# A change to a kernel

A Trainium2 kernel in raw Bass. Each change is traced through the code before it is run; then its result is given, and at the end why.

## The inputs

From the reference program:

~~~python
D_MODEL = 1024
BATCH = 1
SEQ = 512
DEPTH = 2
N_MIXERS = 2
HEAD_DIM = 64
N_HEADS = D_MODEL // HEAD_DIM
FOX_HEADS = N_HEADS
DSA_Q_HEADS = N_HEADS
DSA_KV_HEADS = 4
GROUP = DSA_Q_HEADS // DSA_KV_HEADS
IDX_HEADS = 8
IDX_DIM = 64
TOPK_MAX = 256
Q_BLOCK = 128
D_FF = 2816
CONV_WIDTH = 3
EPS = 1e-6
FORGET_BIAS = 3.0
N_FOX_LAYERS = (DEPTH + 1) // 2
N_DSA_LAYERS = DEPTH // 2
FOX_IN = 3 * FOX_HEADS * HEAD_DIM + FOX_HEADS
DSA_QW = DSA_Q_HEADS * HEAD_DIM
DSA_KVW = DSA_KV_HEADS * HEAD_DIM
DSA_SPLITS = [DSA_QW, DSA_QW + DSA_KVW, DSA_QW + 2 * DSA_KVW,
              DSA_QW + 2 * DSA_KVW + IDX_HEADS * IDX_DIM,
              DSA_QW + 2 * DSA_KVW + IDX_HEADS * IDX_DIM + IDX_DIM]
DSA_IN = DSA_SPLITS[-1] + IDX_HEADS
kernel_name = 'hybrid_fox_dsa_convffn'
_drawn_inputs = setup_inputs
def setup_inputs(seed: int = 0) -> dict:
    key = jax.random.key(seed)
    ks = jax.random.split(key, 24)
    f32 = jnp.float32
    def dense(k, shape, fan_in, mult=1.0):
        return jax.random.normal(k, shape, f32) * (mult * fan_in ** -0.5)
    def gain(k, shape):
        return 1.0 + 0.02 * jax.random.normal(k, shape, f32)
    return {
        'x': jax.random.normal(ks[0], (BATCH, SEQ, D_MODEL), f32),
        'c': jax.random.normal(ks[1], (BATCH, D_MODEL), f32),
        'w_ada': dense(ks[2], (DEPTH, D_MODEL, 6 * D_MODEL), D_MODEL, 0.5),
        'b_ada': 0.01 * jax.random.normal(ks[3], (DEPTH, 6 * D_MODEL), f32),
        'g_norm_mix': gain(ks[4], (DEPTH, D_MODEL)),
        'g_norm_ffn': gain(ks[5], (DEPTH, D_MODEL)),
        'fox_w_in': dense(ks[6], (N_FOX_LAYERS, D_MODEL, FOX_IN), D_MODEL),
        'fox_b_f': FORGET_BIAS + 0.1 * jax.random.normal(ks[7], (N_FOX_LAYERS, FOX_HEADS), f32),
        'fox_g_q': gain(ks[8], (N_FOX_LAYERS, HEAD_DIM)),
        'fox_g_k': gain(ks[9], (N_FOX_LAYERS, HEAD_DIM)),
        'fox_w_out': dense(ks[10], (N_FOX_LAYERS, FOX_HEADS * HEAD_DIM, D_MODEL), FOX_HEADS * HEAD_DIM),
        'dsa_w_in': dense(ks[11], (N_DSA_LAYERS, D_MODEL, DSA_IN), D_MODEL),
        'dsa_g_q': gain(ks[12], (N_DSA_LAYERS, HEAD_DIM)),
        'dsa_g_k': gain(ks[13], (N_DSA_LAYERS, HEAD_DIM)),
        'dsa_g_kidx': gain(ks[14], (N_DSA_LAYERS, IDX_DIM)),
        'dsa_w_out': dense(ks[15], (N_DSA_LAYERS, DSA_QW, D_MODEL), DSA_QW),
        'ffn_w_up': dense(ks[16], (DEPTH, D_MODEL, 2 * D_FF), D_MODEL),
        'ffn_conv_w': dense(ks[17], (DEPTH, CONV_WIDTH, D_FF), CONV_WIDTH),
        'ffn_conv_b': 0.01 * jax.random.normal(ks[18], (DEPTH, D_FF), f32),
        'ffn_w_down': dense(ks[19], (DEPTH, D_FF, D_MODEL), D_FF),
    }
def setup_inputs(seed=0):
    import zlib
    import numpy as np
    out = dict(_drawn_inputs(seed))
    spreads = {}
    factors = {'g_norm_ffn': 3.821,
     'fox_b_f': 28.328,
     'fox_g_q': 7.79,
     'fox_g_k': 6.145,
     'dsa_g_q': 33.493,
     'dsa_g_k': 31.774,
     'dsa_g_kidx': 10.534,
     'ffn_conv_b': 5.371}
    for name, (base, spread) in spreads.items():
        noise = np.random.default_rng([zlib.crc32(name.encode()), seed]).standard_normal(out[name].shape)
        drawn = base * np.exp(spread * noise) if base else spread * noise
        out[name] = __import__('jax').numpy.asarray(drawn.astype(out[name].dtype))
    for name, factor in factors.items():
        out[name] = (out[name] * factor).astype(out[name].dtype)
    return out
~~~

## The kernel

This version passes the check below. Parts that the changes do not touch are left out, as marked.

~~~python
from contextlib import ExitStack
import concourse.bass as bass
from concourse import mybir
F32 = mybir.dt.float32
F32R = mybir.dt.float32r
ALU = mybir.AluOpType
ACT = mybir.ActivationFunctionType
AX_X = mybir.AxisListType.X
ds = bass.ds
P = 128
D = 1024
L = 512
FT = D // P
TT = L // P
HD = 64
NH = D // HD
# ... lines 17 to 24 left out
C_ID, C_CAUSAL, C_BLOCK, C_EVEN, C_ODD, C_HEAD, C_ONE, C_EPS, C_N = 0, 128, 256, 258, 259, 260, 276, 277, 278
FOX_IN, FOX_OUT, FOX_UP, FOX_DOWN = 0, 12, 16, 38
DSA_IDX, DSA_K, DSA_Q, DSA_V, DSA_OUT, DSA_UP, DSA_DOWN = 49, 51, 52, 56, 57, 61, 83
LOADS = 94
UNIT = 1024
V_CONVW, V_CONVB, V_GMIX, V_GFFN, V_ROWS = 0, 66, 88, 96, 104
V_BADA, V_C = 0, 96
G_FOXQ, G_FOXK, G_DSAQ, G_DSAK, G_KIDX, G_BF, G_ROWS = 0, 1, 2, 3, 4, 5, 6
GAIN = [0, 16]
def two_layers(nc, x, c, w_ada, b_ada, g_norm_mix, g_norm_ffn, fox_w_in, fox_b_f, fox_g_q, fox_g_k,
# ... lines 35 to 37 left out
    with ctx:
        def sem(name):
            return ctx.enter_context(nc.semaphore(name))
        def sems(name, n):
            return [sem(f"{name}{i}") for i in range(n)]
        def sb(name, shape, dt=F32, stack=ctx):
            return stack.enter_context(nc.sbuf_tensor(name, shape, dt))
        xT = sb("xT", [P, FT, L])
        hh = sb("hh", [P, FT, L], F32R)
        hl = sb("hl", [P, FT, L], F32R)
# ... lines 48 to 50 left out
        ada_raw = sb("ada_raw", [P, 2, D])
        ada_acc = sb("ada_acc", [P, D])
        nt = sb("nt", [P, 4, L])
        rbs = sb("rbs", [P, L])
        cst = sb("cst", [P, C_N])
        ident_r = sb("ident_r", [P, P], F32R)
        causal_r = sb("causal_r", [P, P], F32R)
        vec = sb("vec", [P, 4, P])
        csil = sb("csil", [P, FT])
        mod = sb("mod", [P, 12, FT])
# ... lines 61 to 67 stand in the diff
        nmax = sb("nmax", [P, 16])
        rowsum = sb("rowsum", [P, 16])
        rrec = sb("rrec", [P, 16])
        widx = sb("widx", [P, TT * IH])
        top8 = sb("top8", [P, 3, 8])
        ident = cst[:, C_ID:C_ID + P]
        with ExitStack() as att:
            qk = sb("qk", [P, 16, L], stack=att)
# ... lines 76 to 92 left out
                smh1 = sb("smh1", [P, FT, 136], F32R, stack=proj)
                sml1 = sb("sml1", [P, FT, 136], F32R, stack=proj)
# ... lines 95 to 101 left out
                v0 = sb("v0", [P, TT, D], stack=fox)
# ... lines 103 to 112 left out
        with ExitStack() as ends:
            xtok = sb("xtok", [P, TT, D], stack=ends)
            vrows = sb("vrows", [P, 4, P], stack=ends)
        with ExitStack() as ends2:
# ... lines 117 to 128 stand in the diff
        vecT_ready, vec_done, csil_done = sem("vecT_ready"), sem("vec_done"), sem("csil_done")
        cst_done, xT_ready = sem("cst_done"), sem("xT_ready")
        x_done = sems("x_done", 5)
        sq_ready = sem("sq_ready")
        sq_added = sem("sq_added")
        ms_ready = sem("ms_ready")
        nD = sem("nD")
        nA = sem("nA")
        rms_ready = sem("rms_ready")
        t_ready, hf_ready, h_ready = sem("t_ready"), sem("hf_ready"), sem("h_ready")
        mul_ready = sem("mul_ready")
        sm_in, sm_hi, sm_ready = sems("sm_in", 2), sems("sm_hi", 2), sems("sm_ready", 2)
        tile_ready = sems("tile_ready", 2)
        kidx_ready = sem("kidx_ready")
        taken = sems("taken", 2)
        hsq_ready = sems("hsq_ready", 2)
        hms_ready = sems("hms_ready", 2)
        hD, hA = sems("hD", 2), sems("hA", 2)
        hrs_ready = sems("hrs_ready", 2)
# ... lines 148 to 150 left out
        f_ready, f_act, f_dve = sem("f_ready"), sem("f_act"), sem("f_dve")
# ... lines 152 to 161 left out
        a_ready, g_ready = sems("a_ready", 2), sems("g_ready", 2)
        tap2, tap1, conv_done, silu_done = sems("tap2_", 2), sems("tap1_", 2), sems("conv_done", 2), sems("silu_done", 2)
# ... lines 164 to 175 left out
        def _(sp):
            def load(n, slot, src, first=False):
                if not first:
                    sp.wait_ge(w_split, 2 * n - 2)
                dst = raw[:, slot, :]
                sp.dma_start(dst.rearrange("p (k c) -> p k c", k=src.shape[1]), src).then_inc(raw_in[slot], 16)
            def load_cols(n, slot, w, col, first=False):
# ... lines 183 to 234 stand in the diff
                load_rows(down, down % 2, ffn_w_down[l], 0)
                with sp.Fori(0, 5) as i:
# ... lines 237 to 257 left out
        def _(pool):
# ... lines 259 to 285 left out
            split_loads(FOX_OUT + 2, DSA_OUT + 1)
            split_heads(1)
# ... lines 288 to 301 stand in the diff
                        pe.wait_ge(w_split, 2 * load_e + u + 1)
                    cols = slice(c * P, (c + 1) * P)
                    for k in range(4):
                        mm = mm3(dst, a[:, k, cols], b[:, k, cols], hh[:, 4 * u + k, :], hl[:, 4 * u + k, :],
# ... lines 306 to 311 stand in the diff
                for m in order:
                    if before:
                        before(m)
                    for u in range(2):
# ... lines 316 to 318 left out
                        xa, xb = xs(u)
                        mm = mm3(bank[m][:], wh[:, s, m * P:(m + 1) * P], wl[:, s, m * P:(m + 1) * P], xa, xb,
# ... lines 321 to 325 left out
            def ada(q):
                pe.wait_ge(ada_used, 8 * q + 8)
                for m in range(FT):
                    mm = pe.matmul(ADA[:, m:m + 1], ada_acc[:, m * P:(m + 1) * P], cst[:, C_ONE:C_ONE + 1], start=True, stop=True)
                mm.then_inc(ada_sum, 1)
            def norm(n):
                pe.wait_ge(sq_added, (FT - 1) * n + FT - 1)
# ... lines 333 to 346 stand in the diff
            def spread(l, te):
                pe.wait_ge(hrs_ready[l], te + 1)
                pe.wait_ge(normed[l], te)
                for j in range(TT):
                    mm = pe.transpose(RB[:, j * P:(j + 1) * P], rbs[:, j * P:(j + 1) * P], ident)
                mm.then_inc(hrb_ready[l], 1)
            def v_load(l, load, load_e, emptied):
                for u in range(2):
                    a, b = unit_cols(load, u)
                    pe.wait_ge(w_split, 2 * load_e + u + 1)
                    for t in range(TT):
                        if u == 0:
                            pe.wait_ge(taken[l], emptied(t))
                        tok = slice(t * P, (t + 1) * P)
                        for k in range(4):
                            kk = 4 * u + k
                            mm = mm3(bank[t][:, 0:256], hh[:, kk, tok], hl[:, kk, tok], a[:, k, :], b[:, k, :],
                                     start=(kk == 0), stop=(kk == 7))
                        if u == 1 and t < TT - 1:
                            mm.then_inc(v_ready[l], 1)
                    mm.then_inc(unit_used, 1)
            def attention(l):
                def scores(i, s):
# ... lines 370 to 374 left out
                    S = bank[s % 2]
# ... lines 376 to 399 left out
                def turn_pair(i, p):
                    pe.wait_ge(o_done, 4 * i + 2 * p + 2)
                    pe.wait_ge(ol_done, 2 * i + p + 1)
                    for t in range(TT):
                        mm = pe.transpose(MISC[:, t * P:(t + 1) * P], oP[:, p, t, :], ident)
                    mm.then_inc(ot_ready, 1)
                with pe.Fori(4 * l, 4 * l + 4) as i:
# ... lines 407 to 415 left out
                            turn_pair(i, 0)
                    values(i, 15)
# ... lines 418 to 447 stand in the diff
                    if m == 0:
                        pe.wait_ge(uf_done[l], UT + 1)
                if l == 0:
                    pe.wait_ge(ada_done, 12)
# ... lines 452 to 458 left out
                    rows_load(n, dn + j, dn + j, lambda u: (uh[:, 2 * j + u, :], ul[:, 2 * j + u, :]), False, j == 10)
# ... lines 460 to 469 stand in the diff
                    pe.wait_ge(x_done[0], m - 3)
                for t in range(TT):
# ... lines 472 to 513 stand in the diff
                    tok = slice(t * P, (t + 1) * P)
# ... lines 515 to 529 stand in the diff
            for e in range(3 * IH):
# ... lines 531 to 556 left out
            for m in range(FT):
# ... lines 558 to 560 left out
                for t in range(TT):
                    mm = pe.transpose(bank[m % 4][:, t * P:(t + 1) * P], xT[:, m, t * P:(t + 1) * P], ident)
                mm.then_inc(oT_ready, 1)
        @block.scalar
        def _(act):
            one = cst[:, C_ONE:C_ONE + 1]
            def squares(n, m):
                act.wait_ge(x_done[n], m + 1)
# ... lines 569 to 581 stand in the diff
                    act.wait_ge(t_ready, FT * n + k + 1)
                    args = dict(scale=mulA[:, n, k:k + 1], bias=mod[:, shift, k:k + 1])
                    act.activation(hh[:, k, :], nt[:, k % 2, :], ACT.Identity, **args)
                    if k >= 2:
                        act.wait_ge(h_ready, FT * n + k - 1)
                    act.activation(nt[:, 2 + k % 2, :], nt[:, k % 2, :], ACT.Identity, **args).then_inc(hf_ready, 1)
            def take(l, te, t, b, gain, sem_, count):
                act.wait_ge(sem_, count)
                if t >= 2:
                    act.wait_ge(hms_ready[l], te - 1)
                act.activation(sqb[:, t % 2, :], bank[b][:], ACT.Square).then_inc(hsq_ready[l], 1)
                if t >= 2:
                    act.wait_ge(normed[l], te - 1)
                act.activation(qg[:, t % 2, :], bank[b][:], ACT.Identity, scale=gain).then_inc(taken[l], 1)
# ... lines 596 to 631 left out
            def mlp_layer(l, up):
# ... lines 633 to 635 left out
                def up_body(i):
                    for c_ in range(2):
                        if c_ == 0:
                            act.wait_ge(a_ready[l], i + 1)
                            act.wait_ge(u_done[l], 2 * i + 1)
                        else:
                            act.wait_ge(unit_used, 2 * (up + 2 * i) + 2)
                        tau = 2 * i + c_
                        act.activation(cv[:, c_, :], bank[c_][:], ACT.Identity, scale=col[:, ds(V_CONVW + 2 * UT + tau, 1)],
                                       bias=col[:, ds(V_CONVB + tau, 1)]).then_inc(tap2[l], 1)
                    for c_ in range(2):
                        act.wait_ge(conv_done[l], 2 * i + c_ + 1)
                        act.activation(cv[:, c_, :], cv[:, c_, :], ACT.Silu).then_inc(silu_done[l], 1)
                    for c_ in range(2):
                        act.wait_ge(uf_done[l], 2 * i + c_ + 2)
# ... lines 651 to 657 stand in the diff
                act.copy(xT[:, m, :], bank[m % 4][:]).then_inc(x_done[0], 1)
                squares(0, m)
            modulate(0)
            act.wait_ge(f_ready, 1)
            act.activation(probs[:, 0, :], MISC[:], ACT.Identity, bias=vec[:, 3, G_BF:G_BF + 1]).then_inc(f_act, 1)
# ... lines 663 to 665 left out
            act.activation(probsT[:, 0, :], probs[:, 1, :], ACT.Exp, scale=-1.0).then_inc(f_act, 1)
            act.wait_ge(f_act, 3)
            act.activation(probsT[:, 1, :], probsT[:, 0, :], ACT.Ln, bias=one).then_inc(f_act, 1)
            def fox_tile(i, c_, first):
                tau = 4 * i + c_
# ... lines 671 to 683 stand in the diff
                else:
                    act.wait_ge(unit_used, 2 * load_e + 2)
                act.copy(dst, bank[t][:, 0:256]).then_inc(taken[l], 1)
            with act.Fori(0, 4) as j:
                for t in range(TT):
                    take_v(0, j, 8 + j, v0[:, t, ds(256 * j, 256)], t)
# ... lines 690 to 692 left out
            mlp_layer(0, FOX_UP)
# ... lines 694 to 700 stand in the diff
                        act.wait_ge(tile_ready[1], j + 1)
# ... lines 702 to 709 stand in the diff
                if e >= 2:
                    act.wait_ge(weighed, e - 1)
# ... lines 712 to 725 stand in the diff
            for m in range(FT):
# ... lines 727 to 729 left out
        def _(dve):
            def add_squares(n, m):
                dve.wait_ge(sq_ready, FT * n + m + 1)
                if m >= 2:
                    dve.wait_ge(sq_added, (FT - 1) * n + m - 1)
                dve.tensor_tensor(nt[:, 0, :], nt[:, 0, :], nt[:, 1 + m % 2, :], ALU.add).then_inc(sq_added, 1)
            def mean_square(ready, count, steps, cols, width):
# ... lines 737 to 748 stand in the diff
                                         in1=ry[:, 0:cols].unsqueeze(2).to_broadcast(wide),
                                         op0=ALU.add, op1=ALU.mult).then_inc(last, 1)
            def modulate(n):
                l, scale = n // 2, 3 * n + 1
                gain = vec[:, l, V_GMIX:V_GFFN] if n % 2 == 0 else vec[:, l, V_GFFN:V_ROWS]
                dve.wait_ge(ada_done, scale + 1)
# ... lines 755 to 761 stand in the diff
                        if k >= 2:
                            dve.wait_ge(hf_ready, FT * n + k - 1)
                        dve.tensor_tensor(nt[:, k % 2, :], xT[:, k, :], RB[:], ALU.mult).then_inc(t_ready, 1)
# ... lines 765 to 768 left out
            def residual(n, last_unit):
                gate = 6 * (n // 2) + (2 if n % 2 == 0 else 5)
                dve.wait_ge(ada_done, gate + 1)
                for m in range(FT):
                    if m < FT - 1:
                        dve.wait_ge(y_ready[n], m + 1)
                    else:
                        dve.wait_ge(unit_used, last_unit)
                    dve.scalar_tensor_tensor(out=xT[:, m, :], in0=bank[m][:], scalar=mod[:, gate, m:m + 1], in1=xT[:, m, :],
                                             op0=ALU.mult, op1=ALU.add).then_inc(x_done[n + 1], 1)
                    if n < 3 and m >= 2:
# ... lines 780 to 792 stand in the diff
                bias = vec[:, 2, V_BADA + 48 * l:V_BADA + 48 * l + 48].rearrange("p (q m) -> p q m", q=6)[:, ds(part, 1), :]
                dve.tensor_tensor(mod[:, ds(q, 1), :], ADA[:, 0:FT].rearrange("p (a m) -> p a m", a=1), bias, ALU.add).then_inc(ada_done, 1)
            def finish_tile(l, te, t, dst):
                dve.wait_ge(hrb_ready[l], te + 1)
                return dve.tensor_tensor(dst, qg[:, t % 2:t % 2 + 1, :], RB[:].rearrange("p (a n) -> p a n", a=1), ALU.mult).then_inc(normed[l], 1)
# ... lines 798 to 804 stand in the diff
                dve.wait_ge(b, 1)
                dve.tensor_tensor(probs[:, 0, :], cum[:], cumh[:].bitcast(F32), ALU.subtract).then_inc(b, 1)
                dve.wait_ge(b, 2)
                dve.tensor_scalar(probs[:, 1, :], probs[:, 0, :], cst[:, C_ODD:C_ODD + 1], None, ALU.mult).then_inc(b, 1)
# ... lines 809 to 860 left out
            def mlp_layer(l, up, last_unit):
# ... lines 862 to 868 stand in the diff
                        dve.scalar_tensor_tensor(out=cv[:, c_, 1:L], in0=bank[c_][:, 0:L - 1], scalar=col[:, ds(V_CONVW + UT + tau, 1)],
                                                 in1=cv[:, c_, 1:L], op0=ALU.mult, op1=ALU.add).then_inc(tap1[l], 1)
# ... lines 871 to 879 stand in the diff
                        if c_ == 0:
                            dve.wait_ge(g_ready[l], i + 1)
                        else:
                            dve.wait_ge(unit_used, 2 * (up + 2 * i + 1) + 2)
                        dve.tensor_tensor(cv[:, c_, :], cv[:, c_, :], bank[2 + c_][:], ALU.mult).then_inc(uf_done[l], 1)
# ... lines 885 to 906 stand in the diff
                return dve.tensor_scalar(gains[:, at:at + n], vec[:, 3, row:row + 1].to_broadcast([P, n]), scale, None, ALU.mult)
            gain_cols(GAIN[0], 8, G_FOXQ, HD ** -0.5)
            gain_cols(GAIN[0] + 8, 8, G_FOXK, 1.0)
# ... lines 910 to 922 stand in the diff
            dve.wait_ge(sm_hi[0], 8)
            for r in range(8):
                dve.tensor_tensor(sml0[:, :, r * NH:(r + 1) * NH], smr0[:], smh0[:, :, r * NH:(r + 1) * NH].bitcast(F32),
# ... lines 926 to 936 left out
            def fox_body(i, first):
                for c_ in range(4):
                    tau = 4 * i + c_
                    if not (first and c_ == 0):
                        head_stats(0, tau - 1)
                    if not (first and c_ < 2):
# ... lines 943 to 958 stand in the diff
            modulate(2)
            dve.wait_ge(sm_in[1], 16)
            parts = ((0, HD, 0), (HD, HD, 0), (P, IH, HD))
            for at, n, src in parts:
                dve.tensor_copy(smh1[:, :, at:at + n], smr1[:, :, src:src + n]).then_inc(sm_hi[1], 1)
# ... lines 964 to 1072 left out
~~~

## The check

Each version is built for the chip and then run in the instruction-level simulator with its race detector on. The run must end, and the outputs must be finite and agree with the reference within bounds. A version can fail by a data race, a semaphore race, a deadlock, NaN or inf, wrong values, a read of memory that it has not written, or a refusal by the build. The simulator fills memory that was never written with NaN and refuses most reads of bytes that still belong to an earlier tile.

## Change 1, to the kernel above

~~~diff
--- before.py
+++ after.py
@@ -61,7 +61,7 @@
         mulA = sb("mulA", [P, 4, FT])
         gains = sb("gains", [P, 32])
         rv = sb("rv", [P, 8])
-        rln = sb("rln", [P, 8])
+        rt = sb("rt", [P, 8])
         ry = sb("ry", [P, 8])
         ra = sb("ra", [P, 8])
         rb2 = sb("rb2", [P, 8])
@@ -117,12 +117,12 @@
             outs = sb("outs", [P, TT, D], stack=ends2)
         bank = [ctx.enter_context(nc.psum_tensor(f"bank{i}", [P, 512], F32)) for i in range(8)]
         ST, RB, MISC, ADA = bank[4], bank[5], bank[6], bank[7]
-        cst_in, vec_in, x_in, alibi_in, out_done = (sem(n) for n in ("cst_in", "vec_in", "x_in", "alibi_in", "out_done"))
+        cst_in, c_in, vec_in, x_in, alibi_in, out_done = (sem(n) for n in ("cst_in", "c_in", "vec_in", "x_in", "alibi_in", "out_done"))
         raw_in = sems("raw_in", 2)
         w_hi = sem("w_hi")
         w_split = sem("w_split")
         unit_used = sem("unit_used")
-        ada_in = sems("ada_in", 2)
+        ada_in = sems("ada_in", 4)
         ada_used = sem("ada_used")
         ada_sum = sem("ada_sum")
         ada_done = sem("ada_done")
@@ -183,52 +183,55 @@
                 load(n, slot, w.rearrange("(k p) c -> p k c", p=P)[:, :, ds(col, 256)], first)
             def load_rows(n, slot, w, k):
                 load(n, slot, w.rearrange("(k p) c -> p k c", p=P)[:, ds(k, 2), :])
-            def ada_chunk(layer, q, part, first=False):
+            def ada_slices(layer, q, part, ks=range(FT)):
+                for k in ks:
+                    sp.wait_ge(ada_used, 8 * q + k - 1)
+                    sp.dma_start(ada_raw[:, k % 2, :], w_ada[layer, k * P:(k + 1) * P, ds(part * D, D)]).then_inc(ada_in[k % 2], 16)
+            def ada_start(q):
                 for k in range(FT):
-                    if not (first and k < 2):
-                        sp.wait_ge(ada_used, 8 * q + k - 1)
-                    sp.dma_start(ada_raw[:, k % 2, :], w_ada[layer, k * P:(k + 1) * P, ds(part * D, D)]).then_inc(ada_in[k % 2], 16)
+                    if 8 * q + k >= 4:
+                        sp.wait_ge(ada_used, 8 * q + k - 3)
+                    sp.dma_start(v0[:, k % 4, :], w_ada[0, k * P:(k + 1) * P, q * D:(q + 1) * D]).then_inc(ada_in[k % 4], 16)
             sp.dma_start(cst[:], consts).then_inc(cst_in, 16)
+            sp.dma_start(vrows[V_BADA:V_C, 2, :], b_ada.rearrange("l (m p) -> (l m) p", p=P)).then_inc(c_in, 16)
+            sp.dma_start(vrows[V_C:V_ROWS, 2, :], c.rearrange("a (m p) -> (a m) p", p=P)).then_inc(c_in, 16)
+            for t in range(TT):
+                sp.dma_start(xtok[:, t, :], x[0, t * P:(t + 1) * P, :]).then_inc(x_in, 16)
+            ada_start(0)
+            load_cols(0, 0, fox_w_in[0], 0, first=True)
             for l in range(2):
                 sp.dma_start(vrows[V_CONVW:V_CONVB, l, :], ffn_conv_w[l].rearrange("w (m p) -> (w m) p", p=P)).then_inc(vec_in, 16)
                 sp.dma_start(vrows[V_CONVB:V_GMIX, l, :], ffn_conv_b[l].rearrange("(m p) -> m p", p=P)).then_inc(vec_in, 16)
                 sp.dma_start(vrows[V_GMIX:V_GFFN, l, :], g_norm_mix[l].rearrange("(m p) -> m p", p=P)).then_inc(vec_in, 16)
                 sp.dma_start(vrows[V_GFFN:V_ROWS, l, :], g_norm_ffn[l].rearrange("(m p) -> m p", p=P)).then_inc(vec_in, 16)
-            sp.dma_start(vrows[V_BADA:V_C, 2, :], b_ada.rearrange("l (m p) -> (l m) p", p=P)).then_inc(vec_in, 16)
-            sp.dma_start(vrows[V_C:V_ROWS, 2, :], c.rearrange("a (m p) -> (a m) p", p=P)).then_inc(vec_in, 16)
-            for r, g in ((G_FOXQ, fox_g_q), (G_FOXK, fox_g_k), (G_DSAQ, dsa_g_q), (G_DSAK, dsa_g_k), (G_KIDX, dsa_g_kidx)):
-                for e in range(2):
-                    sp.dma_start(vrows[r:r + 1, 3, e * HD:(e + 1) * HD], g).then_inc(vec_in, 16)
-            for e in range(8):
-                sp.dma_start(vrows[G_BF:G_BF + 1, 3, e * NH:(e + 1) * NH], fox_b_f).then_inc(vec_in, 16)
-            for t in range(TT):
-                sp.dma_start(xtok[:, t, :], x[0, t * P:(t + 1) * P, :]).then_inc(x_in, 16)
-            load_cols(0, 0, fox_w_in[0], 0, first=True)
+            for row, g, n in ((G_FOXQ, fox_g_q, 2), (G_FOXK, fox_g_k, 2), (G_DSAQ, dsa_g_q, 2), (G_DSAK, dsa_g_k, 2),
+                              (G_KIDX, dsa_g_kidx, 2), (G_BF, fox_b_f, 8)):
+                sp.dma_start(vrows[row:row + 1, 3, :].rearrange("a (e d) -> a e d", e=n),
+                             g.unsqueeze(1).to_broadcast([1, n, P // n])).then_inc(vec_in, 16)
             sp.dma_start(smr0[:], fox_w_in[0].rearrange("(k p) c -> p k c", p=P)[:, :, 3 * D:3 * D + NH]).then_inc(sm_in[0], 16)
-            ada_chunk(0, 0, 0, first=True)
+            ada_start(1)
             load_cols(1, 1, fox_w_in[0], 256, first=True)
-            ada_chunk(0, 1, 1)
-            for s in range(2):
-                load_cols(2 + s, s, fox_w_in[0], (2 + s) * 256)
-            ada_chunk(0, 2, 2)
             with sp.Fori(1, 4) as i:
                 for s in range(2):
-                    load_cols(2 * i + 2 + s, s, fox_w_in[0], 512 * i + 512 + 256 * s)
-                ada_chunk(0, 2 + i, 2 + i)
-            for s in range(2):
-                load_cols(10 + s, s, fox_w_in[0], (10 + s) * 256)
+                    load_cols(2 * i + s, s, fox_w_in[0], 512 * i + 256 * s)
+                    ada_slices(0, 1 + i, 1 + i, range(4 * s, 4 * s + 4))
+            for i in range(2):
+                for s in range(2):
+                    load_cols(8 + 2 * i + s, s, fox_w_in[0], 2048 + 512 * i + 256 * s)
+                    ada_slices(i, 5 + i, 5 * (1 - i), range(4 * s, 4 * s + 4))
             for j in range(4):
                 load_rows(FOX_OUT + j, j % 2, fox_w_out[0], 2 * j)
             def mlp_loads(l, up, down):
-                def columns(i):
+                def columns(i, between=lambda e: None):
                     load_cols(up + 2 * i, up % 2, ffn_w_up[l], 256 * i)
+                    between(0)
                     load_cols(up + 2 * i + 1, (up + 1) % 2, ffn_w_up[l], FF + 256 * i)
+                    between(2)
                 if l == 0:
-                    with sp.Fori(0, 6) as i:
-                        columns(i)
-                        ada_chunk(1, 6 + i, i)
-                    with sp.Fori(6, 11) as i:
-                        columns(i)
+                    with sp.Fori(0, 5) as j:
+                        for e in range(2):
+                            columns(2 * j + e, lambda k: ada_slices(1, 7 + j, 1 + j, range(4 * e + k, 4 * e + k + 2)))
+                    columns(10)
                 else:
                     with sp.Fori(0, 11) as i:
                         columns(i)
@@ -288,14 +291,33 @@
             split_loads(DSA_OUT + 1, LOADS)
         @block.tensor
         def _(pe):
-            def mm3(dst, wa, wb, xa, xb, start, stop):
-                pe.matmul(dst, wa, xa, start=start, stop=False)
+            def mm3(dst, wa, wb, xa, xb, start, stop, signal=None):
+                mm = pe.matmul(dst, wa, xa, start=start, stop=False)
+                if signal:
+                    mm.then_inc(signal, 1)
                 pe.matmul(dst, wa, xb, start=False, stop=False)
                 return pe.matmul(dst, wb, xa, start=False, stop=stop)
             def unit_cols(load, u):
                 n = (2 * load + u) % 4
                 return (wh[:, n, :].rearrange("p (k c) -> p k c", k=4), wl[:, n, :].rearrange("p (k c) -> p k c", k=4))
-            def proj_tile(load, load_e, c, dst, ready):
+            def first_loads(n, load, dsts, readies, more=lambda k: None):
+                for k in range(FT):
+                    u = k // 4
+                    pe.wait_ge(h_ready, FT * n + k + 1)
+                    more(k)
+                    for e in range(2):
+                        a, b = unit_cols(load + e, u)
+                        if k % 4 == 0:
+                            pe.wait_ge(w_split, 2 * (load + e) + u + 1)
+                        for c in range(2):
+                            cols = slice(c * P, (c + 1) * P)
+                            mm = mm3(dsts[2 * e + c], a[:, k % 4, cols], b[:, k % 4, cols], hh[:, k, :], hl[:, k, :],
+                                     k == 0, k == FT - 1, unit_used if (k, e, c) == (FT - 1, 1, 0) else None)
+                            if (k, e, c) == (3, 0, 1) or (k == FT - 1 and c == 1):
+                                mm.then_inc(unit_used, 1)
+                            if k == FT - 1 and c == 0:
+                                mm.then_inc(readies[e], 1)
+            def proj_tile(load, load_e, c, dst, ready, middle=lambda: None):
                 for u in range(2):
                     a, b = unit_cols(load, u)
                     if c == 0:
@@ -306,6 +328,8 @@
                                  start=(u == 0 and k == 0), stop=(u == 1 and k == 3))
                     if c == 1:
                         mm.then_inc(unit_used, 1)
+                    if u == 0:
+                        middle()
                 if c == 0:
                     mm.then_inc(ready, 1)
             def rows_load(n, load, load_e, xs, first, last, order=range(FT), before=None):
@@ -333,14 +357,14 @@
                 for t in range(TT):
                     mm = pe.matmul(ST[:, t:t + 1], nt[:, 0, t * P:(t + 1) * P], cst[:, C_ONE:C_ONE + 1], start=True, stop=True)
                 mm.then_inc(ms_ready, 1)
-                pe.wait_ge(nD, 4 * n + 4)
+                pe.wait_ge(nD, 5 * n + 5)
                 for t in range(TT):
                     mm = pe.transpose(RB[:, t * P:(t + 1) * P], rbs[:, t * P:(t + 1) * P], ident)
                 mm.then_inc(rms_ready, 1)
             def stat(l, te, t):
                 pe.wait_ge(hsq_ready[l], te + 1)
                 if t > 0:
-                    pe.wait_ge(hD[l], 3 * te - 2)
+                    pe.wait_ge(hD[l], 4 * te - 3)
                 for j in range(TT):
                     mm = pe.matmul(ST[:, 2 * j:2 * j + 2], sqb[:, t % 2, j * P:(j + 1) * P], cst[:, C_BLOCK:C_BLOCK + 2], start=True, stop=True)
                 mm.then_inc(hms_ready[l], 1)
@@ -418,30 +442,31 @@
                     turn_pair(i, 1)
             def out_proj(l, load):
                 pe.wait_ge(ol_done, 8 * l + 9)
-                pe.wait_ge(ada_done, 6 if l == 0 else 12)
+                pe.wait_ge(ada_done, 7 if l == 0 else 12)
                 for j in range(4):
                     rows_load(2 * l, load + j, load + j, lambda u: (hh[:, 2 * j + u, :], hl[:, 2 * j + u, :]), j == 0, j == 3)
             def mlp_layer(l, up, dn):
                 n = 2 * l + 1
                 norm(n)
-                pe.wait_ge(h_ready, FT * n + FT)
-                def up_body(i, with_ada):
+                def up_body(i):
                     proj_tile(up, up + 2 * i, 0, bank[0][:], a_ready[l])
                     pe.wait_ge(uf_done[l], 2 * i + 1)
                     proj_tile(up, up + 2 * i, 1, bank[1][:], None)
                     proj_tile(up + 1, up + 2 * i + 1, 0, bank[2][:], g_ready[l])
                     pe.wait_ge(conv_done[l], 2 * i + 2)
                     proj_tile(up + 1, up + 2 * i + 1, 1, bank[3][:], None)
-                    if with_ada:
-                        ada(6 + i)
+                first_loads(n, up, [bank[b][:] for b in range(4)], (a_ready[l], g_ready[l]))
                 if l == 0:
-                    with pe.Fori(0, 6) as i:
-                        up_body(i, True)
-                    with pe.Fori(6, 11) as i:
-                        up_body(i, False)
+                    up_body(1)
+                    ada(7)
+                    with pe.Fori(1, 5) as j:
+                        up_body(2 * j)
+                        up_body(2 * j + 1)
+                        ada(7 + j)
+                    up_body(10)
                 else:
-                    with pe.Fori(0, 11) as i:
-                        up_body(i, False)
+                    with pe.Fori(1, 11) as i:
+                        up_body(i)
                 def hidden(k):
                     return (uh[:, ds(k, 1), :].rearrange("p a n -> p (a n)"), ul[:, ds(k, 1), :].rearrange("p a n -> p (a n)"))
                 def before(m):
@@ -460,10 +485,8 @@
             for s_ in (ol_done, uf_done[0], uf_done[1], u_done[0], u_done[1]):
                 pe.sem_inc(s_, 1)
             pe.wait_ge(cst_in, 16)
-            pe.wait_ge(vec_in, 16 * (8 + 2 + 10 + 8))
-            for j, rows in enumerate((V_ROWS, V_ROWS, V_ROWS, G_ROWS)):
-                mm = pe.transpose(MISC[:, j * P:j * P + rows], vrows[0:rows, j, :], cst[0:rows, C_ID:C_ID + rows])
-            mm.then_inc(vecT_ready, 1)
+            pe.wait_ge(c_in, 32)
+            pe.transpose(MISC[:, 2 * P:2 * P + V_ROWS], vrows[0:V_ROWS, 2, :], cst[0:V_ROWS, C_ID:C_ID + V_ROWS]).then_inc(vecT_ready, 1)
             pe.wait_ge(x_in, 16 * TT)
             for m in range(FT):
                 if m >= 4:
@@ -472,42 +495,56 @@
                     mm = pe.transpose(bank[m % 4][:, t * P:(t + 1) * P], xtok[:, t, m * P:(m + 1) * P], ident)
                 mm.then_inc(xT_ready, 1)
             ada(0)
+            pe.wait_ge(vec_in, 16 * (8 + 6))
+            for j, rows in ((0, V_ROWS), (1, V_ROWS), (3, G_ROWS)):
+                mm = pe.transpose(MISC[:, j * P:j * P + rows], vrows[0:rows, j, :], cst[0:rows, C_ID:C_ID + rows])
+            mm.then_inc(vecT_ready, 1)
             ada(1)
             norm(0)
             pe.wait_ge(sm_ready[0], 8)
-            for k in range(FT):
-                pe.wait_ge(h_ready, FT * 0 + k + 1)
+            def gate_logits(k):
                 mm = mm3(MISC[:], smh0[:, k, :], sml0[:, k, :], hh[:, k, :], hl[:, k, :], k == 0, k == FT - 1)
-            mm.then_inc(f_ready, 1)
-            def fox_body(i, first):
+                if k == FT - 1:
+                    mm.then_inc(f_ready, 1)
+            first_loads(0, 0, [bank[b][:] for b in range(4)], (tile_ready[0], tile_ready[0]), gate_logits)
+            stat(0, 0, 0)
+            def beat(te, t):
+                stat(0, te, t)
+                spread(0, te - 1)
+            def fox_tile(i, c_, middle=lambda: None):
+                pe.wait_ge(taken[0], 4 * i + c_ - 3)
+                proj_tile(c_ // 2, 2 * i + c_ // 2, c_ % 2, bank[c_][:], tile_ready[0], middle)
+                beat(4 * i + c_ - 1, c_ + 3)
+            pe.wait_ge(taken[0], 1)
+            proj_tile(0, 2, 0, bank[0][:], tile_ready[0], lambda: beat(1, 1))
+            beat(2, 2)
+            pe.wait_ge(taken[0], 2)
+            proj_tile(0, 2, 1, bank[1][:], tile_ready[0], lambda: beat(3, 3))
+            beat(4, 4)
+            fox_tile(1, 2)
+            fox_tile(1, 3)
+            ada(2)
+            with pe.Fori(2, 4) as i:
                 for c_ in range(4):
-                    if not first:
-                        pe.wait_ge(taken[0], 4 * i + c_ - 3)
-                    proj_tile(c_ // 2, 2 * i + c_ // 2, c_ % 2, bank[c_][:], tile_ready[0])
-                    if not (first and c_ == 0):
-                        stat(0, 4 * i + c_ - 1, c_ - 1 if first else c_ + 3)
-                    if not (first and c_ < 2):
-                        spread(0, 4 * i + c_ - 2)
-                ada(2 + i)
-            fox_body(0, True)
-            with pe.Fori(1, 4) as i:
-                fox_body(i, False)
-            stat(0, 15, 15)
-            spread(0, 14)
-            with pe.Fori(0, 2) as i:
-                for s in range(2):
-                    v_load(0, s, 8 + 2 * i + s, lambda t: 8 * i + 4 * s + 13 + t)
-            spread(0, 15)
+                    fox_tile(i, c_)
+                ada(1 + i)
+            beat(15, 15)
+            for j in range(4):
+                v_load(0, j % 2, 8 + j, lambda t: 4 * j + 13 + t)
+                if j == 0:
+                    spread(0, 15)
+                if j % 2:
+                    ada(5 + j // 2)
             pe.wait_ge(taken[0], 32)
             pe.wait_ge(normed[0], 16)
             attention(0)
             out_proj(0, FOX_OUT)
             mlp_layer(0, FOX_UP, FOX_DOWN)
             norm(2)
+            first_loads(2, DSA_IDX, [bank[b][:] for b in (1, 2, 3, 0)], (tile_ready[1], tile_ready[1]))
             pe.wait_ge(sm_ready[1], 3)
             for k in range(FT):
-                pe.wait_ge(h_ready, FT * 2 + k + 1)
-                mm = mm3(bank[0][:], smh1[:, k, 0:P], sml1[:, k, 0:P], hh[:, k, :], hl[:, k, :], k == 0, k == FT - 1)
+                mm = mm3(bank[7][:], smh1[:, k, 0:P], sml1[:, k, 0:P], hh[:, k, :], hl[:, k, :], k == 0, k == FT - 1)
             mm.then_inc(kidx_ready, 1)
             for t in range(TT):
                 for k in range(FT):
@@ -515,15 +552,8 @@
                     mm = mm3(MISC[:, IH * t:IH * t + IH], hh[:, k, tok], hl[:, k, tok], smh1[:, k, P:P + IH], sml1[:, k, P:P + IH],
                              k == 0, k == FT - 1)
             mm.then_inc(w_ready, 1)
-            for j in range(2):
-                for c_ in range(2):
-                    if j == 1 and c_ == 1:
-                        pe.wait_ge(taken[1], 1)
-                    proj_tile(DSA_IDX + j, DSA_IDX + j, c_, bank[(1 + 2 * j + c_) % 4][:], tile_ready[1])
-                    if (j, c_) == (0, 0):
-                        stat(1, 0, 0)
-                    if (j, c_) == (0, 1):
-                        spread(1, 0)
+            stat(1, 0, 0)
+            spread(1, 0)
             pe.wait_ge(taken[1], 5)
             pe.wait_ge(normed[1], 1)
             pe.wait_ge(w_taken, 1)
@@ -569,13 +599,11 @@
                 if m >= 3:
                     act.wait_ge(sq_added, (FT - 1) * n + m - 2)
                 act.activation(nt[:, 0 if m == 0 else 1 + m % 2, :], xT[:, m, :], ACT.Square).then_inc(sq_ready, 1)
-            def guess(steps_d, steps_a, d0, a0, cols):
-                act.wait_ge(steps_d, d0 + 1)
-                act.activation(rln[:, 0:cols], rv[:, 0:cols], ACT.Ln).then_inc(steps_a, 1)
-                act.wait_ge(steps_a, a0 + 1)
-                act.activation(ry[:, 0:cols], rln[:, 0:cols], ACT.Exp, scale=-0.5).then_inc(steps_a, 1)
+            def root(steps_d, steps_a, n_d, cols):
+                act.wait_ge(steps_d, n_d)
+                act.activation(rt[:, 0:cols], rv[:, 0:cols], ACT.Sqrt).then_inc(steps_a, 1)
             def modulate(n):
-                guess(nD, nA, 4 * n, 2 * n, TT)
+                root(nD, nA, 5 * n + 1, TT)
                 act.wait_ge(mul_ready, n + 1)
                 shift = 3 * n
                 for k in range(FT):
@@ -651,7 +679,7 @@
                         act.copy(uh[:, ds(2 * i + c_, 1), :], cv[:, c_:c_ + 1, :]).then_inc(uh_done[l], 1)
                 with act.Fori(0, 11) as i:
                     up_body(i)
-            act.wait_ge(vec_done, 4)
+            act.wait_ge(vec_done, 1)
             act.activation(csil[:], vec[:, 2, V_C:V_ROWS], ACT.Silu).then_inc(csil_done, 1)
             for m in range(FT):
                 act.wait_ge(xT_ready, m + 1)
@@ -671,13 +699,13 @@
                 sem_, count = (tile_ready[0], 2 * i + c_ // 2 + 1) if c_ % 2 == 0 else (unit_used, 2 * (2 * i + c_ // 2) + 2)
                 take(0, tau, c_ if first else c_ + 4, c_, gains[:, ds(GAIN[0] + tau, 1)], sem_, count)
                 if not (first and c_ == 0):
-                    guess(hD[0], hA[0], 3 * (tau - 1), 2 * (tau - 1), 8)
+                    root(hD[0], hA[0], 4 * (tau - 1) + 1, 8)
             for c_ in range(4):
                 fox_tile(0, c_, True)
             with act.Fori(1, 4) as i:
                 for c_ in range(4):
                     fox_tile(i, c_, False)
-            guess(hD[0], hA[0], 3 * 15, 2 * 15, 8)
+            root(hD[0], hA[0], 4 * 15 + 1, 8)
             def take_v(l, je, load_e, dst, t):
                 if t < TT - 1:
                     act.wait_ge(v_ready[l], 3 * je + t + 1)
@@ -694,7 +722,6 @@
             for m in range(FT):
                 squares(2, m)
             modulate(2)
-            take(1, 0, 0, 0, gains[:, GAIN[1]:GAIN[1] + 1], kidx_ready, 1)
             for j in range(2):
                 for c_ in range(2):
                     if c_ == 0:
@@ -702,8 +729,8 @@
                     else:
                         act.wait_ge(unit_used, 2 * (DSA_IDX + j) + 2)
                     act.copy(qidx[:, 2 * j + c_, :], bank[(1 + 2 * j + c_) % 4][:]).then_inc(taken[1], 1)
-                    if (j, c_) == (0, 0):
-                        guess(hD[1], hA[1], 0, 0, 8)
+            take(1, 0, 0, 7, gains[:, GAIN[1]:GAIN[1] + 1], kidx_ready, 1)
+            root(hD[1], hA[1], 1, 8)
             for e in range(3 * IH):
                 n = (2 + e % 3) * P
                 act.wait_ge(is_ready, e + 1)
@@ -712,14 +739,14 @@
                 act.activation(probs[:, e % 2, 0:n], bank[6 + e % 2][:, 0:n], ACT.Relu).then_inc(relu_done, 1)
             take(1, 1, 1, 1, gains[:, GAIN[1] + 1:GAIN[1] + 2], tile_ready[1], 3)
             take(1, 2, 2, 2, gains[:, GAIN[1] + 2:GAIN[1] + 3], unit_used, 2 * DSA_K + 2)
-            guess(hD[1], hA[1], 3, 2, 8)
+            root(hD[1], hA[1], 5, 8)
             with act.Fori(0, 2) as i:
                 for c_ in range(4):
                     tau = 4 * i + c_ + 3
                     sem_, count = (tile_ready[1], 2 * i + c_ // 2 + 4) if c_ % 2 == 0 else (unit_used, 2 * (DSA_Q + c_ // 2 + 2 * i) + 2)
                     take(1, tau, c_ + 3, (3 + c_) % 4, gains[:, ds(GAIN[1] + tau, 1)], sem_, count)
-                    guess(hD[1], hA[1], 3 * (tau - 1), 2 * (tau - 1), 8)
-            guess(hD[1], hA[1], 3 * 10, 2 * 10, 8)
+                    root(hD[1], hA[1], 4 * (tau - 1) + 1, 8)
+            root(hD[1], hA[1], 4 * 10 + 1, 8)
             for t in range(TT):
                 take_v(1, 0, DSA_V, v1[:, t, :], t)
             attention(1)
@@ -737,12 +764,14 @@
                 dve.wait_ge(ready, count)
                 dve.tensor_scalar(rv[:, 0:cols], ST[:, 0:cols], 1.0 / width, EPS, ALU.mult, ALU.add).then_inc(steps, 1)
             def newton(steps_d, steps_a, d0, a0, cols, last):
-                dve.wait_ge(steps_a, a0 + 2)
+                dve.wait_ge(steps_a, a0 + 1)
+                dve.reciprocal(ry[:, 0:cols], rt[:, 0:cols]).then_inc(steps_d, 1)
+                dve.wait_ge(steps_d, d0 + 2)
                 dve.tensor_tensor(ra[:, 0:cols], ry[:, 0:cols], ry[:, 0:cols], ALU.mult).then_inc(steps_d, 1)
-                dve.wait_ge(steps_d, d0 + 2)
+                dve.wait_ge(steps_d, d0 + 3)
                 dve.scalar_tensor_tensor(out=rb2[:, 0:cols], in0=ra[:, 0:cols], scalar=-0.5, in1=rv[:, 0:cols],
                                          op0=ALU.mult, op1=ALU.mult).then_inc(steps_d, 1)
-                dve.wait_ge(steps_d, d0 + 3)
+                dve.wait_ge(steps_d, d0 + 4)
                 wide = [P, cols, L // cols]
                 dve.scalar_tensor_tensor(out=rbs[:].rearrange("p (a b) -> p a b", a=cols),
                                          in0=rb2[:, 0:cols].unsqueeze(2).to_broadcast(wide), scalar=1.5,
@@ -755,7 +784,7 @@
                 dve.scalar_tensor_tensor(out=mulA[:, n, :], in0=mod[:, scale, :], scalar=1.0, in1=gain,
                                          op0=ALU.add, op1=ALU.mult).then_inc(mul_ready, 1)
                 mean_square(ms_ready, n + 1, nD, TT, float(D))
-                newton(nD, nA, 4 * n, 2 * n, TT, nD)
+                newton(nD, nA, 5 * n, n, TT, nD)
                 dve.wait_ge(rms_ready, n + 1)
                 for k in range(FT + 1):
                     if k < FT:
@@ -780,13 +809,18 @@
                         add_squares(n + 1, m - 1)
                 if n < 3:
                     add_squares(n + 1, FT - 1)
-            def ada_slice(q, k):
-                dve.wait_ge(ada_in[k % 2], 16 * (4 * q + k // 2 + 1))
+            def ada_slice(q, k, start=False):
+                if start:
+                    src = v0[:, k % 4, :]
+                    dve.wait_ge(ada_in[k % 4], 16 * (2 * q + k // 4 + 1))
+                else:
+                    src = ada_raw[:, k % 2, :]
+                    dve.wait_ge(ada_in[k % 2], 16 * (4 * q + k // 2 - 3))
                 if k == 0:
-                    dve.tensor_scalar(ada_acc[:], ada_raw[:, 0, :], csil[:, 0:1], None, ALU.mult).then_inc(ada_used, 1)
+                    dve.tensor_scalar(ada_acc[:], src, csil[:, 0:1], None, ALU.mult).then_inc(ada_used, 1)
                 else:
                     dve.wait_ge(ada_used, 8 * q + k)
-                    dve.scalar_tensor_tensor(out=ada_acc[:], in0=ada_raw[:, k % 2, :], scalar=csil[:, k:k + 1], in1=ada_acc[:],
+                    dve.scalar_tensor_tensor(out=ada_acc[:], in0=src, scalar=csil[:, k:k + 1], in1=ada_acc[:],
                                              op0=ALU.mult, op1=ALU.add).then_inc(ada_used, 1)
             def ada_out(l, q, part):
                 dve.wait_ge(ada_sum, q + 1)
@@ -798,7 +832,7 @@
             def head_stats(l, te):
                 mean_square(hms_ready[l], te + 1, hD[l], 8, float(HD))
             def head_newton(l, te):
-                newton(hD[l], hA[l], 3 * te, 2 * te, 8, hrs_ready[l])
+                newton(hD[l], hA[l], 4 * te, te, 8, hrs_ready[l])
             def bias_rows(l):
                 b = bias_step[l]
                 dve.tensor_copy(cumh[:], cum[:]).then_inc(b, 1)
@@ -862,7 +896,7 @@
                 n = 2 * l + 1
                 modulate(n)
                 col = vec[:, l, :]
-                def up_body(i, with_ada):
+                def up_body(i, slices=lambda: None):
                     for c_ in range(2):
                         tau = 2 * i + c_
                         dve.wait_ge(tap2[l], tau + 1)
@@ -871,9 +905,7 @@
                         dve.wait_ge(tap1[l], tau + 1)
                         dve.scalar_tensor_tensor(out=cv[:, c_, 2:L], in0=bank[c_][:, 0:L - 2], scalar=col[:, ds(V_CONVW + tau, 1)],
                                                  in1=cv[:, c_, 2:L], op0=ALU.mult, op1=ALU.add).then_inc(conv_done[l], 1)
-                    if with_ada:
-                        for k in range(FT):
-                            ada_slice(6 + i, k)
+                    slices()
                     for c_ in range(2):
                         tau = 2 * i + c_
                         dve.wait_ge(silu_done[l], tau + 1)
@@ -885,22 +917,29 @@
                         dve.wait_ge(uh_done[l], tau + 1)
                         dve.tensor_tensor(ul[:, ds(tau, 1), :], cv[:, c_:c_ + 1, :], uh[:, ds(tau, 1), :].bitcast(F32),
                                           ALU.subtract).then_inc(u_done[l], 1)
-                    if with_ada:
-                        ada_out(1, 6 + i, i)
                 if l == 0:
-                    with dve.Fori(0, 6) as i:
-                        up_body(i, True)
-                    with dve.Fori(6, 11) as i:
-                        up_body(i, False)
+                    with dve.Fori(0, 5) as j:
+                        for e in range(2):
+                            up_body(2 * j + e, lambda: [ada_slice(7 + j, k) for k in range(4 * e, 4 * e + 4)])
+                        ada_out(1, 7 + j, 1 + j)
+                    up_body(10)
                 else:
                     with dve.Fori(0, 11) as i:
-                        up_body(i, False)
+                        up_body(i)
                 residual(n, last_unit)
             dve.wait_ge(cst_in, 16)
             dve.tensor_copy(ident_r[:], ident)
             dve.tensor_copy(causal_r[:], cst[:, C_CAUSAL:C_CAUSAL + P]).then_inc(cst_done, 1)
             dve.wait_ge(vecT_ready, 1)
-            for j, rows in enumerate((V_ROWS, V_ROWS, V_ROWS, G_ROWS)):
+            dve.tensor_copy(vec[:, 2, 0:V_ROWS], MISC[:, 2 * P:2 * P + V_ROWS]).then_inc(vec_done, 1)
+            dve.wait_ge(csil_done, 1)
+            for k in range(FT):
+                ada_slice(0, k, start=True)
+            ada_out(0, 0, 0)
+            for m in range(1, FT):
+                add_squares(0, m)
+            dve.wait_ge(vecT_ready, 2)
+            for j, rows in ((0, V_ROWS), (1, V_ROWS), (3, G_ROWS)):
                 dve.tensor_copy(vec[:, j, 0:rows], MISC[:, j * P:j * P + rows]).then_inc(vec_done, 1)
             dve.wait_ge(vec_done, 4)
             def gain_cols(at, n, row, scale):
@@ -910,13 +949,9 @@
             gain_cols(GAIN[1], 1, G_KIDX, 1.0)
             gain_cols(GAIN[1] + 1, 2, G_DSAK, 1.0)
             gain_cols(GAIN[1] + 3, 8, G_DSAQ, HD ** -0.5).then_inc(cst_done, 1)
-            for m in range(1, FT):
-                add_squares(0, m)
-            dve.wait_ge(csil_done, 1)
-            for q in range(2):
-                for k in range(FT):
-                    ada_slice(q, k)
-                ada_out(0, q, q)
+            for k in range(FT):
+                ada_slice(1, k, start=True)
+            ada_out(0, 1, 1)
             dve.wait_ge(sm_in[0], 16)
             for r in range(8):
                 dve.tensor_copy(smh0[:, :, r * NH:(r + 1) * NH], smr0[:]).then_inc(sm_hi[0], 1)
@@ -943,16 +978,23 @@
                         finish_tile(0, tau - 2, c_, qk[:, ds(tau - 2, 1), :])
                     if not (first and c_ == 0):
                         head_newton(0, tau - 1)
-                    ada_slice(2 + i, 2 * c_)
-                    ada_slice(2 + i, 2 * c_ + 1)
-                ada_out(0, 2 + i, 2 + i)
+                    if not first:
+                        ada_slice(1 + i, 2 * c_)
+                        ada_slice(1 + i, 2 * c_ + 1)
+                if not first:
+                    ada_out(0, 1 + i, 1 + i)
             fox_body(0, True)
             with dve.Fori(1, 4) as i:
                 fox_body(i, False)
             head_stats(0, 15)
             finish_tile(0, 14, 14, qk[:, 14:15, :])
             head_newton(0, 15)
-            finish_tile(0, 15, 15, qk[:, 15:16, :])
+            for i in range(2):
+                for k in range(FT):
+                    ada_slice(5 + i, k)
+                    if (i, k) == (0, 3):
+                        finish_tile(0, 15, 15, qk[:, 15:16, :])
+                ada_out(i, 5 + i, 5 * (1 - i))
             attention(0)
             residual(0, 2 * (FOX_OUT + 3) + 2)
             mlp_layer(0, FOX_UP, 2 * (FOX_DOWN + 10) + 2)
~~~

### Trace

1. Hunks in order.
 - `rln` becomes `rt` [P,8].
 - New semaphore `c_in`; `ada_in` grows from 2 to 4.
 - SP: the first two ada chunks go through `v0` (4 slots), later ones through `ada_raw` in halves between weight loads; gain rows become broadcast DMAs.
 - PE: `mm3` gains `signal`; new `first_loads` interleaves four banks; `proj_tile` gains `middle`.
 - `nD` goes to 5 steps, `hD` to 4.
 - PE MLP: iteration 0 of `up_body` becomes `first_loads`; ada 7 to 11 ride on pairs.
 - PE start: vector row 2 is transposed early; the fox loop is unrolled into `beat`/`fox_tile`; DSA index tiles use `first_loads`, kidx moves to bank 7.
 - ACT: `guess` (Ln, Exp) becomes `root` (Sqrt).
 - DVE: `reciprocal` in `newton`; `ada_slice(start)`; slices moved around.

2. `rt`. ACT writes it in `root` after `steps_d` reaches 4te+1; DVE reads it after `steps_a, a0 + 1`. Can ACT overwrite `rt` before the previous reciprocal has read it? The signal for te comes from `mean_square` te, which DVE runs after `newton` te-1. Closed by DVE order and `dve.wait_ge(steps_d, d0 + 2)`.

3. Step counts. Head: mean 1, reciprocal 2, ra 3, rb2 4; `rbs` goes to `hrs_ready`. The `stat` wait 4te-3 is 1 at te=1 and 57 at te=15, both the mean of te-1. Norm: five increments, so 5n+5 is 5, 10, 15, 20. Both agree.

4. `ada_in`. q=0,1 give each of the four semaphores 4 increments, 64. For q=2, k=0 DVE waits 16*(8+0-3)=80, the first `ada_raw` DMA. For q=11, k=7: 16*(44+3-3)=704; ten q of 4 increments give 640 plus 64, equal. Are two DMAs in flight on one semaphore? At q=1, k=0 SP waits `ada_used` 5, so slice 4, last in slot 0, is consumed. For `ada_raw`, 8q+k-1 means slice 8q+k-2 is used. Fine.

5. `v0` as staging. `xtok` and `vrows` (18 KiB) sit where `qk` (32 KiB) starts, so they do not reach `v0`. Whether `v0` shares bytes with `smr0` lies in omitted lines; no guess.

6. Vector rows. `c_in` is 2 DMAs, 32. `vec_in` is 8+6=14. The broadcast of g (1,64) to [1,2,64] matches `a e d`; `fox_b_f` gives [1,8,16]. PE writes MISC again after `ada(0)`, which waits for `ada_used` 8, after the DVE copy of row 2. `vec_done` is 1+3=4. Ordered.

7. `first_loads` in fox. `unit_used`: (k=3,e=0,c=1) gives 1; (7,0,1) gives 2; the first matmul of (7,1,0) gives 3; (7,1,1) gives 4. ACT reads bank 0 at `tile_ready` 1, bank 1 at `unit_used` 2, bank 2 at `tile_ready` 2, bank 3 at 4. The Trainium skill states that matmuls complete in program order, so each count means its bank is complete.

8. Fox refill. After `first_loads`, bank 0 is rewritten behind `pe.wait_ge(taken[0], 1)`, bank 1 behind 2, bank 2 behind `fox_tile`'s 4+2-3=3, bank 3 behind 4. `taken` is ACT's last read of each bank. Every refill has its wait.

9. Deadlock in fox? SP issues load 3 after slice (2,3), which waits `ada_used` 18: DVE slices (2,0),(2,1) at i=1, c_=0. These need `head_stats(0, 3)`, from `beat(3, 3)`, which uses load 2 only. Load 4 waits for slice (2,5), at c_=2, after `beat(5, 5)` on load 3. Middle trip i=2: load 5 needs slice (3,1), after `beat(7, 3)` on load 4. Last: load 9 needs slice (5,1), which needs no PE beyond `beat(15, 15)`; `finish_tile(0,15)` needs `spread(0, 15)` after `v_load` of load 8, already issued. No cycle.

10. ADA before attention. `ada_out(1,6,0)` now follows the increment of `normed` to 16. Does attention write bank 7 early? Those lines are left out; `out_proj`, which writes all eight banks, waits for `ada_done` 7. Open only for the unseen part.

11. MLP, iteration 0. Counts first: `FOX_UP`=16, `unit_used` enters at 32; (7,0,1) gives 34, which ACT's `2 * (up + 2 * i) + 2` awaits; (7,1,1) gives 36, DVE's count for bank 3. These hold.

12. MLP, removed block. Iteration 0 of the old `up_body` contained `pe.wait_ge(uf_done[l], 1)`, satisfied by the initial increment, and `pe.wait_ge(conv_done[l], 2)` before bank 3. The second also protected bank 0 for the next trip: `proj_tile(up, up + 2 * i, 0, bank[0][:], a_ready[l])` has no bank wait of its own. What now stands between `first_loads` and `up_body(1)`? The lines are adjacent: `first_loads(n, up, ...)`, `if l == 0:`, `up_body(1)`.

13. Readers of bank 0 for i=0: ACT tap 2 after `a_ready` 1, DVE `in0=bank[c_][:, 0:L - 1]` after `tap2`, DVE `in0=bank[c_][:, 0:L - 2]` after `tap1`. The last increments `conv_done`. PE's next write to bank 0 waits only inside `proj_tile`: `w_split` at 2*18+1=37.

14. Does `w_split` 37 imply the readers are done? Load 18 is gated on SP by `w_split` 34, that is load 16 being split. Slot 0 of `wh` is freed by `unit_used` 33, given at k=3. Splitting for these loads is in the pool block, and neither the printed ACT nor DVE `up_body` splits weights. Nothing there depends on a convolution. SP's `ada_slices` at j=0 come after load 18 at e=0 has no place either: between loads 16 and 18 it issues slices (7,0) to (7,3), and (7,2), (7,3) wait `ada_used` 57, 58.

15. Those `ada_used` waits need correction of step 14 for layer 0. DVE runs `slices()` after both convolutions of i=0, so `ada_used` 57 and 58 follow `conv_done` 2 in DVE order. Load 18 is issued after (7,3), wait 58. So in layer 0 the chain conv, slice (7,1), SP, load 18, split, PE does order bank 0. The race is closed there, by `sp.wait_ge(ada_used, 8 * q + k - 1)`.

16. Layer 1 has no such chain: SP uses plain `columns(i)`, `between=lambda e: None`, and PE runs `first_loads` then `with pe.Fori(1, 11) as i: up_body(i)`. At i=1, bank 0 waits only for `w_split` of load 63, which needs load 61 split and `unit_used` from k=3. DVE is free to be still reading bank 0 for tau 0. PE has perhaps 9 matmuls between `a_ready` and the new write, against three chained 512-column passes on ACT and DVE. No line orders them. From i=2 on, `conv_done` 4 in the preceding trip covers bank 0. The Trainium skill says a TensorE write with a VectorE read on one bank and quadrant is a collision, not arbitrated.

17. DSA index: banks 1,2,3,0 with `tile_ready[1]` and `unit_used` 104, 106 agree; bank 7 waits on `taken` 5 before scores. Nothing further.

18. Weighing: the certain missing edge is PE's write of bank 0 at i=1 of layer 1 against ACT's tap and DVE's `tap1`/convolution reads of i=0. Counts elsewhere agree and no deadlock was found. The forecast is a data race on PSUM bank 0.

Verdict before the run: it fails with a data race (chance of passing: 8 in 100).

### Result

The version failed with a data race.

~~~text
PsumBankConflict: PSUM bank conflict (core 0): Activation READ(bank0) and the earlier PE WRITE(bank0) both use PSUM bank 0, partitions 0-31, and nothing orders them: the earlier instruction is PE instruction #5157 and engine Activation is only synchronized with PE instructions through #5147.
Prior Instruction I-4720 :  PE Matmult wait:S[w_split]>=R[PE_tmp_4717] out=[dt.float32@bank0_set:[[512, 128], [1, 512]]] in=[dt.float32r@hh_set:[[4096, 128], [1, 512]], dt.float32r@wh_set+2048:[[4096, 128], [1, 128]]] start_tensor_calc=True stop_tensor_calc=False tile_size=(128, 128) tile_position=(0, 0) 
Current Instruction I-6320 : ACT Activation out=[dt.float32@cv_set:[[1024, 128], [1, 512]]] in=[dt.float32@bank0_set:[[512, 128], [1, 512]], dt.float32@vec_set:R[Activation_tmp_6312][[512, 128], [1, 1]], dt.float32@vec_set:R[Activation_tmp_6318][[512, 128], [1, 1]], 0] func=ActivationFunctionType.Identity  update:S[tap2_1]++1
~~~

## Trying a fix

Step 16 found it. `tap2_1` marks layer 1; #5147 is the matmul carrying `a_ready`, the nine after it finish `first_loads`, and #5157 opens `up_body` at trip 1. Restoring `conv_done[l]` 2 there covers the tap and both DVE reads; `a_ready` covers none.

~~~diff
--- before.py
+++ after.py
@@ -457,4 +457,5 @@
                     proj_tile(up + 1, up + 2 * i + 1, 1, bank[3][:], None)
                 first_loads(n, up, [bank[b][:] for b in range(4)], (a_ready[l], g_ready[l]))
+                pe.wait_ge(conv_done[l], 2)
                 if l == 0:
                     up_body(1)
~~~

Both increments of `conv_done[l]` at trip 0 follow DVE's last reads of bank 0, which follow ACT's tap, so the refill comes after every reader. The convolutions need only counts that `first_loads` has already raised, so the wait adds no cycle, in layer 0 either. Banks 1 to 3 stay behind `uf_done` 3. The main risk is a later fault hidden in what remains of layer 1. Chance of passing: 91 in 100.

The patched version passed the check.

The run confirms that with `conv_done[l]` at 2 no further fault shows; the patched version was not run on a chip. The patch cures the fault. The first count of `conv_done[l]` already covers bank 0's readers, so the wait for 2 gives up, in layer 1, bank 0's refill beside the convolution on bank 1. The forecast's "need only counts that `first_loads` has already raised" is too narrow: ACT's tap also waits for `u_done[l]` 1, raised at the start by `pe.sem_inc`.

## Why change 1 failed

Before the change, trip 0 of `up_body` ran `pe.wait_ge(conv_done[l], 2 * i + 2)`, which held trip 1's write to bank 0. `first_loads` replaced that trip without the wait. The rule comes from the message and from the Trainium skill's page on PSUM: two engines on one bank and quadrant are not arbitrated. A chip could collide or overwrite trip 0 before it is read (not run).

The trace in hindsight. Steps 12, 13 and 16 decided it: the lost `conv_done` wait, the readers of bank 0, and layer 1 having no other chain.

Step 14 is false for layer 0: "Nothing there depends on a convolution". Slice (7,3) waits for `ada_used` 58, which DVE gives after both convolutions, and load 18 is issued after it. Step 15 corrects this.

Step 14's words "come after load 18 at e=0" also contradict the order it then states, in which slices (7,0) to (7,3) precede load 18. Step 17's counts are wrong: with `DSA_IDX` = 49, ACT's `2 * (DSA_IDX + j) + 2` is 100 and 102, not 104 and 106. `first_loads(2, DSA_IDX, ...)` enters at 98 and gives 100 at (7,0,1) and 102 at (7,1,1), so its conclusion that they agree stands. Step 1's "in halves" holds for chunks 2 to 6 only: chunks 7 to 11 go two slices at a time between loads.

Step 16's claim that load 63 needs `unit_used` from k=3 rests on the left-out split block. The message settles that no such path orders the pair. Steps 5 and 10 rest on left-out lines; the patched version changes neither place and passed the check.

To carry over. When the first trip of a loop is peeled into a new routine, list the waits of the old first trip and check which later accesses each one guarded. Check every layer separately, since a side chain through DMA loads may order one and not the other.
